# A change to a kernel

A Trainium2 kernel in raw Bass. Each change is traced through the code before it is run; then its result is given, and at the end why.

## The inputs

From the reference program:

~~~python
D_MODEL = 1024
BATCH = 1
SEQ = 256
DEPTH = 2
N_MIXERS = 2
N_GDN_LAYERS = (DEPTH + 1) // 2
N_SB_LAYERS = DEPTH // 2
GDN_HEAD_DIM = 128
GDN_QK_HEADS = D_MODEL // 128
GDN_V_HEADS = 2 * GDN_QK_HEADS
GDN_KEY_DIM = GDN_QK_HEADS * GDN_HEAD_DIM
GDN_VAL_DIM = GDN_V_HEADS * GDN_HEAD_DIM
GDN_CONV_K = 4
GDN_CONV_DIM = 2 * GDN_KEY_DIM + GDN_VAL_DIM
GDN_IN_DIM = GDN_CONV_DIM + GDN_VAL_DIM + 2 * GDN_V_HEADS
GDN_CHUNK = 64
SB_HEAD_DIM = 128
SB_HEADS = D_MODEL // SB_HEAD_DIM
SB_DIM = SB_HEADS * SB_HEAD_DIM
SB_BLOCK = 128
FF_DIM = 7 * D_MODEL // 2
N_EXPERTS = 8
TOP_K = 2
DEEPNORM_ALPHA = (2.0 * DEPTH) ** 0.25
DEEPNORM_BETA = (8.0 * DEPTH) ** -0.25
LN_EPS = 1e-5
RMS_EPS = 1e-6
kernel_name = 'hybrid_gdn_stickbreak_moe_deepnorm'
~~~

The reference program's inputs, by name, type and shape:

~~~text
x: float32 [1, 256, 1024]
gdn_w_in: float32 [1, 1024, 6176]
gdn_conv_w: float32 [1, 4, 4096]
gdn_a_log: float32 [1, 16]
gdn_dt_bias: float32 [1, 16]
gdn_norm_w: float32 [1, 128]
gdn_w_out: float32 [1, 2048, 1024]
sb_w_in: float32 [1, 1024, 3072]
sb_w_out: float32 [1, 1024, 1024]
ffn_w_gate: float32 [1, 1024, 3584]
ffn_w_up: float32 [1, 1024, 3584]
ffn_w_down: float32 [1, 3584, 1024]
moe_router: float32 [1, 1024, 8]
moe_w_gate: float32 [1, 8, 1024, 3584]
moe_w_up: float32 [1, 8, 1024, 3584]
moe_w_down: float32 [1, 8, 3584, 1024]
ln_g: float32 [2, 2, 1024]
ln_b: float32 [2, 2, 1024]
~~~

## The kernel

This version passes the check below. Parts that the changes do not touch are left out, as marked.

~~~python
from contextlib import ExitStack
import concourse.bass as bass
from concourse import mybir
ALU = mybir.AluOpType
ACT = mybir.ActivationFunctionType
AX_X = mybir.AxisListType.X
F32 = mybir.dt.float32
F32R = mybir.dt.float32r
I32 = mybir.dt.int32
ds = bass.ds
P = 128
SEQ = 256
NT = SEQ // P
D = 1024
KD = D // P
QK = 8
VH = 16
HPG = 4
QPG = HPG // 2
GROUPS = 2
# ... lines 21 to 24 left out
FF = 3584
FC = FF // 512
NE = 8
# ... lines 28 to 39 left out
A_UNITS = 24
OUT_UNITS = 8
FFN_UNITS = 6 * FC
SBIN_UNITS = 12
SBOUT_UNITS = 4
U_OUT = A_UNITS
U_FFN = U_OUT + OUT_UNITS
U_SBIN = U_FFN + FFN_UNITS
U_SBOUT = U_SBIN + SBIN_UNITS
U_MOE = U_SBOUT + SBOUT_UNITS
TURNS = VH // (GROUPS * HPG)
# ... lines 51 to 54 left out
class Stages:
    def __init__(self, sem, names, lead=False):
        self.sem = sem
        self.names = list(names)
        self.lead = len(self.names) if lead else 0
        assert len(set(self.names)) == len(self.names)
    def after(self, name, turn=0):
        return turn * len(self.names) + self.names.index(name) + 1 + self.lead
def hybrid_trunk(nc, x, gdn_w_in, gdn_conv_w, gdn_a_log, gdn_dt_bias, gdn_norm_w, gdn_w_out,
                 sb_w_in, sb_w_out, ffn_w_gate, ffn_w_up, ffn_w_down,
                 moe_router, moe_w_gate, moe_w_up, moe_w_down, ln_g, ln_b, out):
    with ExitStack() as ctx:
        def sb(name, shape, dt=F32, where=ctx):
            return where.enter_context(nc.sbuf_tensor(name, shape, dt))
        def sem(name):
            return ctx.enter_context(nc.semaphore(name))
# ... lines 71 to 73 left out
        X = sb("X", [P, NT, D])
        cst = sb("cst", [P, 7 + len(LEVELS), P])
        IDENT, LE, GT, LT, NGE, ONES, NONES = (cst[:, i, :] for i in range(7))
# ... lines 77 to 81 left out
        rw = sb("rw", [P, KD, NE])
        rwh = sb("rwh", [P, KD, NE], F32R)
        rwl = sb("rwl", [P, KD, NE], F32R)
        stats = sb("stats", [P, NT, 2, 6])
# ... lines 86 to 91 stand in the diff
        zs = sb("zs", [P, NT, VH * P], F32, gdn)
        kT = sb("kT", [P, QK, SEQ], F32, gdn)
# ... lines 94 to 101 left out
        ssq = sb("ssq", [P, 2 * QK, NT], F32, gdn)
        rsn = sb("rsn", [P, 2 * QK, NT], F32, gdn)
# ... lines 104 to 106 left out
        xT0h = sb("xT0h", [P, KD, SEQ], F32R, pa)
        xT0l = sb("xT0l", [P, KD, SEQ], F32R, pa)
# ... lines 109 to 112 left out
        E_ = sb("E_", [P, NT, HPG, P], F32, pc)
        ET = sb("ET", [P, NT, HPG, P], F32, pc)
        XB = sb("XB", [P, NT, HPG, P], F32, pc)
        DB = sb("DB", [P, NT, HPG, P], F32, pc)
        DTB = sb("DTB", [P, NT, HPG, P], F32, pc)
        CB = sb("CB", [P, NT, HPG, P], F32, pc)
# ... lines 119 to 128 left out
        oTh = sb("oTh", [P, VH, SEQ], F32R, po)
        oTl = sb("oTl", [P, VH, SEQ], F32R, po)
# ... lines 131 to 136 left out
        lnrow = sb("lnrow", [P, 2, D], F32, late)
        xTh = sb("xTh", [P, KD, SEQ], F32R, late)
        xTl = sb("xTl", [P, KD, SEQ], F32R, late)
# ... lines 140 to 167 left out
        rs = {n: sb("rs_" + n, [P, NT, 1], F32, fm) for n in
# ... lines 169 to 177 left out
        fm.close()
        raw_in = [sem(f"raw_in{i}") for i in range(RAW)]
        hi_done = sem("hi_done")
        lo_done = sem("lo_done")
        unit_used = sem("unit_used")
        x_in = sem("x_in")
        small_in = sem("small_in")
        cst_step = sem("cst_step")
        ln_in = sem("ln_in")
        out_done = sem("out_done")
        xt_pe, xt_hi, xt_lo = sem("xt_pe"), sem("xt_hi"), sem("xt_lo")
        A_pe = Stages(sem("A_pe"), ["t1A", "t1B", "t2A", "t2B"])
        A_act = Stages(sem("A_act"), ["preA", "c0A", "preB", "z", "siluA", "c0B", "tokA", "siluB", "tokB"], True)
        A_dve = Stages(sem("A_dve"), [f"{j}{m}{c}" for c in "AB" for j in (2, 1, 0) for m in range(4)])
        S_pe = Stages(sem("S_pe"), ["cw", "baT", "ba", "gc", "gl", "kT0", "kT1", "kT2", "kT3", "qT0", "qT1", "qT2", "qT3"])
# ... lines 193 to 199 left out
        C_pool = Stages(sem("C_pool"), ["G.0", "MB.0", "G.2", "MB.2", "MB.1", "MB.3", "G.1", "G.3"]
                        + [f"C{b}.{c}" for b in LEVELS for c in ln] + ["vb", "zn", "kd.0", "kd.1"])
        C_pe = Stages(sem("C_pe"), [f"{n}.{c}" for n in ("kk", "df", "dT", "T1") for c in ln]
                      + [f"{n}{b}.{c}" for b in inv for n in ("X", "U", "T") for c in ln if b < 64 or n != "T"]
                      + ["v0.0", "v0.1", "S.0", "O0.0", "S.1", "O0.1", "PK.0", "PQ.0", "PK.1", "PQ.1",
# ... lines 205 to 224 stand in the diff
        B_act = Stages(sem("B_act"), ["c0", "c1", "c2"], True)
        T_pe = Stages(sem("T_pe"), ["q", "k", "z", "R", "o"])
        T_act = Stages(sem("T_act"), ["q", "a", "e", "l", "p", "oh"])
        T_dve = Stages(sem("T_dve"), ["k", "sp", "m0", "m1", "mn", "n0", "n1", "ol"])
        R_pe = Stages(sem("R_pe"), ["lg", "rk"])
        R_act = Stages(sem("R_act"), ["rwh", "ex", "xh"])
# ... lines 231 to 244 left out
        def unit_hi(j):
            return w_hi[:, j % SPLIT, :]
        def unit_lo(j):
            return w_lo[:, j % SPLIT, :]
        def units(j, turn=0):
            return j + 6 * turn + 1 + CREDIT
        block = ctx.enter_context(nc.Block())
        @block.sync
        def _(sp):
            def load(j, turn, src, k):
# ... lines 255 to 261 stand in the diff
                        load(2 * c + half, i, cols(gdn_w_in[0], half, c0), 4)
            for u in range(OUT_UNITS):
                if u == 2:
                    sp.wait_ge(C_dve.sem, C_dve.after("o1.1", TURNS - 1))
# ... lines 266 to 292 left out
            sp.wait_ge(R_dve.sem, R_dve.after("ni"))
            n = sp.value_load(idi[0:1, 0:1], min_val=NE, max_val=NE + MAX_OVER)
            with sp.If(n > NE):
                with sp.Fori(NE, n) as r:
                    e = sp.value_load(idi[0:1, ds(r - (NE - 1), 1)], min_val=0, max_val=NE - 1)
# ... lines 298 to 306 stand in the diff
            pool.wait_ge(cst_step, 1)
            nc.gpsimd.affine_select(out=IDENT, in_=IDENT, compare_op=ALU.not_equal, fill=1.0, base=0, pattern=[[-1, P]],
# ... lines 309 to 345 left out
            with pool.Fori(0, TURNS) as i:
# ... lines 347 to 377 left out
                for grp in range(GROUPS):
                    pool.wait_ge(C_pe.sem, C_pe.after(f"U64.{2 * grp}", i))
                    kq = tok[:, ds(QK + 4 * i + QPG * grp, QPG), 0, :]
                    nc.gpsimd.tensor_tensor(Dc[2 * grp].rearrange("p (q r) d -> p q r d", r=2),
                                            kq.unsqueeze(2).broadcast_to([P, QPG, 2, P]),
                                            kdec[:, ds(8 * i + 4 * grp, HPG)].rearrange("p (q r) -> p q r", r=2)
# ... lines 384 to 394 stand in the diff
            act.sem_inc(A_act.sem, A_act.lead)
            act.sem_inc(B_act.sem, B_act.lead)
            act.sem_inc(C_act.sem, C_act.lead)
# ... lines 398 to 405 left out
            act.dma_start(rw[:], moe_router[0].rearrange("(k p) n -> p k n", p=P)).then_inc(small_in, 16)
            def hi(j, turn=0):
# ... lines 408 to 426 stand in the diff
            nc.scalar.activation(bah[:], baw, ACT.Copy).then_inc(S_act.sem, 1)
            nc.scalar.activation(rwh[:], rw[:], ACT.Copy).then_inc(R_act.sem, 1)
# ... lines 429 to 479 left out
            for h in range(QK):
                for t in range(NT):
                    last = nc.scalar.activation(kT[:, h, t * P:(t + 1) * P], tok[:, h, t, :], ACT.Square,
                                                accum_out=ssq[:, h, t:t + 1])
            last.then_inc(S_act.sem, 1)
            act.wait_ge(S_act.sem, S_act.after("sq"))
            act.wait_ge(S_dve.sem, S_dve.after("sq"))
# ... lines 487 to 502 left out
            with act.Fori(0, TURNS) as i:
# ... lines 504 to 510 left out
                for b in inv:
# ... lines 512 to 514 left out
                    for c in range(LANES):
                        if b < 64:
                            act.wait_ge(C_pe.sem, C_pe.after(f"T{b}.{c}", i))
                            nc.scalar.activation(flat(Dc[c]), ps[:, 4 + c, :], ACT.Copy).then_inc(C_act.sem, 1)
                for n, dst, bank in (("v0", Xc, 0), ("S", Cc, 1)):
                    for grp in range(GROUPS):
                        act.wait_ge(C_pe.sem, C_pe.after(f"{n}.{grp}", i))
                        nc.scalar.activation(flat(dst[2 * grp]), ps[:, 2 * grp + bank, :], ACT.Copy).then_inc(C_act.sem, 1)
# ... lines 523 to 546 stand in the diff
                    act.wait_ge(S["t"], n + 1)
                    nc.scalar.activation(hs[:], ps[:, g_bank:g_bank + tiles, :], ACT.Silu).then_inc(S["s"], 1)
                def hidden(n):
                    act.wait_ge(S["t"], n + 2)
                    nc.scalar.activation(hTh[:].rearrange("p t m d -> p t (m d)"), ps[:, t_bank:t_bank + tiles, :],
                                         ACT.Copy).then_inc(S["hh"], 1)
# ... lines 553 to 558 left out
                with act.Fori(0, FC - 1) as c:
# ... lines 560 to 562 left out
                    silu(done + c + 1, units(base + 5, turn + c))
                    hi(base + 9, turn + c)
                    hi(base + 10, turn + c)
# ... lines 566 to 579 stand in the diff
                for c, (bank, ahead) in enumerate(((4, (2, 3)), (6, (4,)), (0, (5, 6)))):
                    for j in ahead:
                        hi(U_SBIN + j, i)
                    act.wait_ge(unit_used, units(U_SBIN + 2 * c + 1, i))
                    nc.scalar.activation(qkv[:, :, ds(i * 1536 + c * 512, 512)], ps[:, bank:bank + 2, :], ACT.Copy)\
                      .then_inc(B_act.sem, 1)
                hi(U_SBIN + 7, i)
            for grp in range(2):
# ... lines 588 to 592 left out
                nc.scalar.activation(spl[:], spl[:], ACT.Exp, scale=-1.0).then_inc(T_act.sem, 1)
# ... lines 594 to 596 left out
                nc.scalar.activation(att[:], att[:], ACT.Exp).then_inc(T_act.sem, 1)
                act.wait_ge(T_pe.sem, T_pe.after("o", grp))
# ... lines 599 to 606 stand in the diff
            nc.scalar.activation(rs["ex"][:], rs["df"][:], ACT.Exp).then_inc(R_act.sem, 1)
            nc.scalar.activation(Xh[:], X[:], ACT.Copy).then_inc(R_act.sem, 1)
            def gathered(r):
                act.wait_ge(K_pe.sem, K_pe.after("hi", r))
                nc.scalar.activation(xeh[:].rearrange("p k s -> p (k s)"), ps[:, 5:7, :].rearrange("p b n -> p (b n)"),
                                     ACT.Copy).then_inc(K_act.sem, 1)
# ... lines 613 to 630 left out
        def _(pe):
            pe.sem_inc(unit_used, CREDIT)
            pe.sem_inc(C_pe.sem, C_pe.lead)
            for S in (dense, moe):
                pe.sem_inc(S["t"], 1)
            def split3(o, lh, ll, rh, rl, start, stop):
# ... lines 637 to 651 stand in the diff
                        for k in range(2):
                            w = slice(k * D + half * 512, k * D + half * 512 + 512)
# ... lines 654 to 672 stand in the diff
                for m in range(4):
                    for t in range(NT):
# ... lines 675 to 678 left out
            def to_tokens(c, i):
                pe.wait_ge(A_act.sem, A_act.after("silu" + "AB"[c], i))
                for t in range(NT):
                    for m in range(4):
                        last = nc.tensor.transpose(ps[:, 4 + 2 * c + t, m * P:(m + 1) * P], cacc[:, c, m, t * P:(t + 1) * P],
                                                   IDENT)
# ... lines 685 to 694 stand in the diff
                    pe.wait_ge(S_dve.sem, S_dve.after("bal"))
                    for k in range(KD):
                        last = split3(ps[0:32, 6, 0:SEQ], bah[:, k, :], bal[:, k, :], xT0h[:, k, :], xT0l[:, k, :],
# ... lines 698 to 745 left out
            with pe.Fori(0, TURNS) as i:
# ... lines 747 to 815 left out
                for grp in range(GROUPS):
                    c0 = 2 * grp
                    pe.wait_ge(C_dve.sem, C_dve.after(f"r.{grp}", i))
                    heads(c0 + 1, lambda h: DTc[c0 + 1][:, h, :], lambda h: Cc[c0 + 1][:, h, :])
                for grp in range(GROUPS):
                    c0 = 2 * grp
# ... lines 822 to 845 stand in the diff
                    wide(j + 2, turn, 0, u_banks, xh, xl)
                    wide(j + 3, turn, 1, u_banks, xh, xl)
# ... lines 848 to 851 left out
                    for t in tiles:
                        for m in range(4):
# ... lines 854 to 864 stand in the diff
                        nc.tensor.matmul(ps[:, bank + half, :], zeros[:, 0:P], zeros[:], start=True, stop=True)
                with pe.Fori(0, FC - 1) as c:
# ... lines 867 to 885 stand in the diff
                    if grp and part:
                        pe.wait_ge(T_act.sem, T_act.after("oh", 0))
# ... lines 888 to 917 left out
            pe.wait_ge(T_act.sem, T_act.after("oh", 1))
            pe.wait_ge(T_dve.sem, T_dve.after("ol", 1))
# ... lines 920 to 931 stand in the diff
            last.then_inc(R_pe.sem, 1)
            pe.wait_ge(R_dve.sem, R_dve.after("mask"))
# ... lines 934 to 952 left out
            pe.wait_ge(R_act.sem, R_act.after("xh"))
            pe.wait_ge(R_dve.sem, R_dve.after("xl"))
# ... lines 955 to 958 left out
                pe.wait_ge(K_dve.sem, K_dve.after("l0", r))
# ... lines 960 to 965 left out
                pe.wait_ge(K_act.sem, K_act.after("hi", r + 1))
                pe.wait_ge(K_dve.sem, K_dve.after("l7", r + 1))
# ... lines 968 to 975 left out
        def _(dve):
            V = nc.vector
            dve.sem_inc(lo_done, CREDIT)
            dve.sem_inc(C_dve.sem, C_dve.lead)
            dve.sem_inc(added, 1)
            for S in (dense, moe):
                dve.sem_inc(S["h"], 1)
                dve.sem_inc(S["hl"], 1)
# ... lines 984 to 1018 stand in the diff
            V.tensor_tensor(bal[:], baw, bah[:].bitcast(F32), ALU.subtract).then_inc(S_dve.sem, 1)
            dve.wait_ge(R_act.sem, R_act.after("rwh"))
            V.tensor_tensor(rwl[:], rw[:], rwh[:].bitcast(F32), ALU.subtract).then_inc(R_dve.sem, 1)
# ... lines 1022 to 1055 left out
            dve.wait_ge(S_dve.sem, S_dve.after("b1"))
# ... lines 1057 to 1062 left out
            dve.wait_ge(S_dve.sem, S_dve.after("sp"))
# ... lines 1064 to 1073 left out
            dve.wait_ge(S_act.sem, S_act.after("sd"))
            V.reciprocal(rsn[:], rsn[:]).then_inc(S_dve.sem, 1)
            dve.wait_ge(S_dve.sem, S_dve.after("rs"))
# ... lines 1077 to 1088 left out
            with dve.Fori(0, TURNS) as i:
# ... lines 1090 to 1120 left out
                def o(grp, t):
                    return tok[:, ds(16 + 8 * i + HPG * grp, HPG), t, :]
# ... lines 1123 to 1129 left out
                for grp in range(GROUPS):
                    r = Cc[2 * grp + 1]
                    dve.wait_ge(C_pe.sem, C_pe.after(f"PK.{grp}", i))
                    V.tensor_tensor(r, heads(4 + 2 * grp), per_head(beg1, grp), ALU.mult).then_inc(C_dve.sem, 1)
                for grp in range(GROUPS):
# ... lines 1135 to 1140 stand in the diff
                     .then_inc(C_dve.sem, 1)
                for grp in range(GROUPS):
# ... lines 1143 to 1171 stand in the diff
                    dve.wait_ge(S["s"], n + 2)
                    V.tensor_tensor(hs[:], hs[:], ps[:, u_bank:u_bank + tiles, :], ALU.mult).then_inc(S["h"], 1)
# ... lines 1174 to 1183 left out
                with dve.Fori(0, FC - 1) as c:
                    for j in (6, 7, 8, 9):
                        lo(base + j, turn + c)
                    hidden(done + c + 1, units(base + 7, turn + c))
                    lo(base + 10, turn + c)
# ... lines 1189 to 1201 stand in the diff
            for grp in range(2):
                for_diag = LT.unsqueeze(1).broadcast_to([P, 4, P])
# ... lines 1204 to 1208 left out
                dve.wait_ge(T_dve.sem, T_dve.after("sp", grp))
# ... lines 1210 to 1214 left out
                for w in (slice(0, P), slice(SEQ, 384)):
                    V.tensor_tensor(att[:, :, w], att[:, :, w], for_diag, ALU.mult).then_inc(T_dve.sem, 1)
                dve.wait_ge(T_act.sem, T_act.after("oh", grp))
                V.tensor_tensor(aTl[:, 4 * grp:4 * grp + 4, :], ps[:, 4:8, 0:SEQ],
# ... lines 1219 to 1227 stand in the diff
            def experts(v):
                return v.broadcast_to([P, NT, NE])
# ... lines 1230 to 1282 left out
            dve.wait_ge(R_act.sem, R_act.after("xh"))
            step("xl", V.tensor_tensor(Xl[:], X[:], Xh[:].bitcast(F32), ALU.subtract))
# ... lines 1285 to 1290 left out
                dve.wait_ge(K_pe.sem, K_pe.after("lo", r))
# ... lines 1292 to 1296 left out
            with dve.Fori(0, n) as r:
# ... lines 1298 to 1307 left out
                for t in range(NT):
                    V.scalar_tensor_tensor(out=X[:, t], in0=ps[:, 4 + 2 * t:6 + 2 * t, :].rearrange("p b n -> p (b n)"),
# ... lines 1310 to 1316 stand in the diff
    import numpy as np
    import concourse.bacc as bacc
# ... lines 1319 to 1329 left out
~~~

## The check

Each version is built for the chip and then run in the instruction-level simulator with its race detector on. The run must end, and the outputs must be finite and agree with the reference within bounds. A version can fail by a data race, a semaphore race, a deadlock, NaN or inf, wrong values, a read of memory that it has not written, or a refusal by the build. The simulator fills memory that was never written with NaN and refuses most reads of bytes that still belong to an earlier tile. The race detector takes semaphore waits and drains, with what follows from them, as order. Queue order serves between TensorE's matmuls and transposes, except in the row-tile case below; on another engine it does not order a compute instruction's write after an earlier compute instruction's read, whatever the distance. It also counts as data races, when nothing orders them, two engines on one PSUM bank and 32-partition quadrant, reads included; two matmuls from different row tiles of one tiling mode into one bank and quadrant; and two Pool instructions in which different Q7 cores both read or both write the same 16 partitions, the cores being counted from each operand's start partition. A wait on an engine's compute instruction covers its earlier compute instructions. Most reads of SBUF or PSUM bytes last written under another tensor's name are refused, padding included.

## Change 1, to the kernel above

~~~diff
--- before.py
+++ after.py
@@ -86,6 +86,7 @@
         mv = sb("mv", [P, NT, 2])
         sdev = sb("sdev", [P, NT, 1])
         rstd = sb("rstd", [P, NT, 1])
+        warm = sb("warm", [P, 4, 1])
         ps = ctx.enter_context(nc.psum_tensor("ps", [P, 8, 512], F32))
         gdn = ExitStack()
         tok = sb("tok", [P, 32, NT, P], F32, gdn)
@@ -205,20 +206,22 @@
                          "v1.0", "v1.1", "AV.0", "AV.1"], True)
         C_act = Stages(sem("C_act"), ["cq"] + [f"{n}.{c}" for n in ("e", "eT") for c in ln]
                        + [f"{n}{b}.{c}" for b in inv for n in ("x", "d") for c in ln if b < 64 or n != "d"]
-                       + [f"{n}.{g}" for n in ("v0s", "Ss", "v1s") for g in range(GROUPS)], True)
+                       + [f"{n}.{g}" for n in ("v0s", "Ss", "v1s", "sq1") for g in range(GROUPS)], True)
         C_dve = Stages(sem("C_dve"), ["ck"] + [f"{n}.{c}" for c in ln for n in ("L1", "L")]
                        + [f"A1.{c}" for c in ln] + [f"{n}.{c}" for c in ln for n in ("d1", "dt1")]
                        + [f"u2.{c}" for c in ln] + [f"A.{c}" for c in ln]
                        + [f"u{b}.{c}" for b in inv[1:] for c in ln]
-                       + [f"{n}.{g}" for n in ("o0", "r1", "r", "o1a", "o1") for g in range(GROUPS)], True)
+                       + [f"{n}.{g}" for n in ("o0", "r1", "r", "sq0", "o1a", "o1") for g in range(GROUPS)], True)
         O_pe, O_act, O_dve, O_pool = (Stages(sem(n), s) for n, s in (
-            ("O_pe", [f"t{q}" for q in range(8)]),
-            ("O_act", ["sq", "sd"] + [f"h{q}" for q in range(8)]),
-            ("O_dve", ["sq", "rs", "n", "z"] + [f"l{q}" for q in range(8)]),
+            ("O_pe", [f"t{c}" for c in range(8)]),
+            ("O_act", ["sd"] + [f"h{c}" for c in range(8)]),
+            ("O_dve", ["rs", "g0", "g1", "l0", "g2", "l1", "g3", "l2", "g4", "l3", "g5", "l4", "l5", "l6", "l7"]),
             ("O_pool", ["n", "z"])))
-        ln_dve = [Stages(sem(f"ln_dve{k}"), [f"{n}{t}" for t in range(NT) for n in ("r", "sa", "sb", "ag") if n != "r" or k < 3]
-                         + [f"{n}{t}" for t in range(NT) for n in ("rc", "n", "g", "b")]) for k in range(4)]
+        ln_dve = [Stages(sem(f"ln_dve{k}"), [n for n in ("r0", "sa0", "sb0", "ag0", "r1", "rc0", "g0", "b0",
+                                                         "sa1", "sb1", "ag1", "rc1", "g1", "b1") if n[0] != "r" or n[1] == "c" or k < 3])
+                  for k in range(4)]
         ln_act = [Stages(sem(f"ln_act{k}"), ["sd0", "sd1"]) for k in range(4)]
+        y_done = sem("y_done")
         names = ("t", "s", "hh", "h", "hl")
         dense = {n: sem("dense_" + n) for n in names}
         moe = {n: sem("moe_" + n) for n in names}
@@ -255,7 +258,8 @@
                 sp.wait_ge(lo_done, units(j - RAW, turn))
                 sp.dma_start(raw[:, j % RAW, :].rearrange("p (k n) -> p k n", k=k), src)\
                   .then_inc(raw_in[j % RAW], 16)
-            sp.dma_start(X[:], x[0].rearrange("(t p) d -> p t d", p=P)).then_inc(x_in, 16)
+            for t in range(NT):
+                sp.dma_start(X[:, t], x[0, t * P:(t + 1) * P, :]).then_inc(x_in, 16)
             with sp.Fori(0, 4) as i:
                 for c, c0 in enumerate((i * 1024, i * 1024 + 512, i * 512 + Z0)):
                     for half in range(2):
@@ -298,9 +302,10 @@
                     expert(FC * r, e)
             for half in range(2):
                 load(U_MOE + half, FC * n, cols(wg_all, half, 0), 4)
-            sp.wait_ge(ln_dve[3].sem, ln_dve[3].after("b1"))
-            sp.dma_start(out[0].rearrange("(t p) d -> p t d", p=P), X[:]).then_inc(out_done, 16)
-            sp.wait_ge(out_done, 16)
+            for t in range(NT):
+                sp.wait_ge(ln_dve[3].sem, ln_dve[3].after(f"b{t}"))
+                sp.dma_start(out[0, t * P:(t + 1) * P, :], X[:, t]).then_inc(out_done, 16)
+            sp.wait_ge(out_done, 16 * NT)
         @block.gpsimd
         def _(pool):
             nc.gpsimd.memset(IDENT, 0.0).then_inc(cst_step, 1)
@@ -384,11 +389,11 @@
                                             .unsqueeze(3).broadcast_to([P, QPG, 2, P]), ALU.mult).then_inc(C_pool.sem, 1)
             pool.wait_ge(O_dve.sem, O_dve.after("rs"))
             pool.wait_ge(C_pool.sem, C_pool.after("zn", TURNS - 1))
-            o1 = tok[:, 16:32, 1, :]
-            nc.gpsimd.tensor_tensor(o1, o1, rsn[:, :, 1].unsqueeze(2).broadcast_to([P, VH, P]), ALU.mult)\
+            v = tok[:, 28:32]
+            nc.gpsimd.tensor_tensor(v, v, rsn[:, 12:16].unsqueeze(3).broadcast_to([P, 4, NT, P]), ALU.mult)\
               .then_inc(O_pool.sem, 1)
             pool.wait_ge(O_pool.sem, O_pool.after("n"))
-            nc.gpsimd.tensor_tensor(o1, o1, zs[:, 1, :].rearrange("p (h d) -> p h d", d=P), ALU.mult)\
+            nc.gpsimd.tensor_tensor(v, v, zs[:, :, 12 * P:].rearrange("p t (h d) -> p h t d", d=P), ALU.mult)\
               .then_inc(O_pool.sem, 1)
         @block.scalar
         def _(act):
@@ -408,19 +413,24 @@
                 act.wait_ge(raw_in[j % RAW], 16 * (turn + j // RAW + 1))
                 act.wait_ge(unit_used, units(j - SPLIT, turn))
                 nc.scalar.activation(unit_hi(j), raw[:, j % RAW, :], ACT.Copy).then_inc(hi_done, 1)
-            def transposed(k, th, bank):
-                for q in range(4):
-                    act.wait_ge(xt_pe, 4 * k + q + 1)
-                    nc.scalar.activation(th[:, 2 * q:2 * q + 2, :].rearrange("p a b -> p (a b)"), ps[:, bank + q, :],
+            def transposed(k, t, th, bank):
+                for half in range(2):
+                    act.wait_ge(xt_pe, 4 * k + 2 * t + half + 1)
+                    nc.scalar.activation(th[:, 4 * half:4 * half + 4, t * P:(t + 1) * P],
+                                         ps[:, bank + 2 * t + half, :].rearrange("p (k s) -> p k s", s=P),
                                          ACT.Copy).then_inc(xt_hi, 1)
-            def layer_norm(k):
+            def layer_norm(k, th=None, bank=None):
+                nc.scalar.activation(warm[:, k], rw[:, 0, 0:1], ACT.Sqrt, scale=0.0)
                 for t in range(NT):
                     act.wait_ge(ln_dve[k].sem, ln_dve[k].after(f"ag{t}"))
                     nc.scalar.activation(sdev[:, t], mv[:, t, 1:2], ACT.Sqrt, bias=LN_EPS).then_inc(ln_act[k].sem, 1)
+                    if th is not None:
+                        transposed(k + 1, t, th, bank)
             def load_ln(k):
                 act.dma_start(lnrow[:, 0, :], ln_g[k // 2, k % 2].partition_broadcast(P)).then_inc(ln_in, 16)
                 act.dma_start(lnrow[:, 1, :], ln_b[k // 2, k % 2].partition_broadcast(P)).then_inc(ln_in, 16)
-            transposed(0, xT0h, 0)
+            for t in range(NT):
+                transposed(0, t, xT0h, 4)
             hi(0)
             hi(1)
             act.wait_ge(small_in, SMALL)
@@ -523,24 +533,27 @@
                 for grp in range(GROUPS):
                     act.wait_ge(C_pe.sem, C_pe.after(f"v1.{grp}", i))
                     nc.scalar.activation(flat(Xc[2 * grp + 1]), ps[:, 2 * grp + 1, :], ACT.Copy).then_inc(C_act.sem, 1)
-            act.wait_ge(C_dve.sem, C_dve.after("o1.1", TURNS - 1))
-            act.wait_ge(C_pe.sem, C_pe.after("AV.1", TURNS - 1))
-            for h in range(VH):
-                last = nc.scalar.activation((XB, DB)[h // 8][:, (h // 4) % 2, h % 4, :], tok[:, 16 + h, 1, :], ACT.Square,
-                                            accum_out=ssq[:, h, 1:2])
-            last.then_inc(O_act.sem, 1)
-            act.wait_ge(O_act.sem, O_act.after("sq"))
-            act.wait_ge(O_dve.sem, O_dve.after("sq"))
+                for grp, scratch in enumerate((E_[:, 1], CB[:, 0])):
+                    act.wait_ge(C_dve.sem, C_dve.after(f"o1.{grp}", i))
+                    for h in range(HPG):
+                        n = 8 * i + HPG * grp + h
+                        last = nc.scalar.activation(scratch[:, h, :], tok[:, ds(16 + n, 1), 1, :]
+                                                    .rearrange("p a d -> p (a d)"), ACT.Square,
+                                                    accum_out=ssq[:, ds(n, 1), 1:2].rearrange("p a b -> p (a b)"))
+                    last.then_inc(C_act.sem, 1)
+            act.wait_ge(C_dve.sem, C_dve.after("sq0.1", TURNS - 1))
+            act.wait_ge(C_act.sem, C_act.after("sq1.1", TURNS - 1))
             nc.scalar.activation(rsn[:], ssq[:], ACT.Sqrt, scale=1.0 / P, bias=RMS_EPS).then_inc(O_act.sem, 1)
-            for q in range(8):
-                act.wait_ge(O_pe.sem, O_pe.after(f"t{q}"))
-                nc.scalar.activation(oTh[:, 2 * q:2 * q + 2, :].rearrange("p a b -> p (a b)"), ps[:, q, :], ACT.Copy)\
+            for c in range(8):
+                if c > 3:
+                    hi(U_OUT + c - 2)
+                act.wait_ge(O_pe.sem, O_pe.after(f"t{c}"))
+                nc.scalar.activation(oTh[:, 2 * c:2 * c + 2, :].rearrange("p a b -> p (a b)"), ps[:, 4 + c % 4, :], ACT.Copy)\
                   .then_inc(O_act.sem, 1)
-            act.wait_ge(O_pe.sem, O_pe.after("t7"))
             load_ln(0)
-            for u in range(OUT_UNITS):
-                hi(U_OUT + 2 + u)
-            layer_norm(0)
+            for u in range(6, OUT_UNITS + 2):
+                hi(U_OUT + u)
+            layer_norm(0, xTh, 4)
             def ffn(base, turn, S, done, tiles, g_bank, t_bank, hs, hTh):
                 def silu(n, gate):
                     act.wait_ge(unit_used, gate)
@@ -566,14 +579,12 @@
                     hi(base + 11, turn + c)
                     hidden(done + c + 1)
                 return turn + FC - 1
-            transposed(1, xTh, 4)
             act.wait_ge(ln_dve[0].sem, ln_dve[0].after("b1"))
             load_ln(1)
             end = ffn(U_FFN, 0, dense, 0, NT, 0, 2, hs0, hTh0)
             hi(U_FFN + 6, end)
             hi(U_FFN + 7, end)
-            layer_norm(1)
-            transposed(2, xTh, 0)
+            layer_norm(1, xTh, 0)
             act.wait_ge(ln_dve[1].sem, ln_dve[1].after("b1"))
             load_ln(2)
             with act.Fori(0, 2) as i:
@@ -599,8 +610,7 @@
                 nc.scalar.activation(aTh[:, 4 * grp:4 * grp + 4, :], ps[:, 4:8, 0:SEQ], ACT.Copy).then_inc(T_act.sem, 1)
             for u in range(SBOUT_UNITS):
                 hi(U_SBOUT + 2 + u)
-            layer_norm(2)
-            transposed(3, xTh, 4)
+            layer_norm(2, xTh, 4)
             act.wait_ge(ln_dve[2].sem, ln_dve[2].after("b1"))
             load_ln(3)
             act.wait_ge(R_dve.sem, R_dve.after("df"))
@@ -637,15 +647,27 @@
                 nc.tensor.matmul(o, lh, rh, start=start, stop=False, skip_group_check=True)
                 nc.tensor.matmul(o, lh, rl, start=False, stop=False, skip_group_check=True)
                 return nc.tensor.matmul(o, ll, rh, start=False, stop=stop, skip_group_check=True)
+            def wide_tile(j, half, bank, t, xh, xl):
+                for k in range(4):
+                    kk, w = half * 4 + k, slice(k * 512, (k + 1) * 512)
+                    last = split3(ps[:, bank, :], xh[:, kk, t * P:(t + 1) * P], xl[:, kk, t * P:(t + 1) * P],
+                                  unit_hi(j)[:, w], unit_lo(j)[:, w], kk == 0, kk == KD - 1)
+                return last
             def wide(j, turn, half, banks, xh, xl):
                 pe.wait_ge(lo_done, units(j, turn))
                 for t, bank in enumerate(banks):
-                    for k in range(4):
-                        kk, w = half * 4 + k, slice(k * 512, (k + 1) * 512)
-                        last = split3(ps[:, bank, :], xh[:, kk, t * P:(t + 1) * P], xl[:, kk, t * P:(t + 1) * P],
-                                      unit_hi(j)[:, w], unit_lo(j)[:, w], kk == 0, kk == KD - 1)
+                    last = wide_tile(j, half, bank, t, xh, xl)
                 return last.then_inc(unit_used, 1)
-            def deep(j, turn, banks, lhs, start, stop):
+            def wide_first(j, k, banks, xh, xl):
+                for t, bank in enumerate(banks):
+                    for half in range(2):
+                        pe.wait_ge(xt_lo, 4 * k + 2 * t + half + 1)
+                        if t == 0:
+                            pe.wait_ge(lo_done, units(j + half))
+                        last = wide_tile(j + half, half, bank, t, xh, xl)
+                        if t == NT - 1:
+                            last.then_inc(unit_used, 1)
+            def deep(j, turn, banks, lhs, start, stop, final=False):
                 pe.wait_ge(lo_done, units(j, turn))
                 for t, bank in enumerate(banks):
                     for half in range(2):
@@ -654,19 +676,19 @@
                             lh, ll = lhs(t, k)
                             last = split3(ps[:, bank + half, :], lh, ll, unit_hi(j)[:, w], unit_lo(j)[:, w],
                                           start and k == 0, stop and k == 1)
+                    if final and t == 0:
+                        last.then_inc(y_done, 1)
                 return last.then_inc(unit_used, 1)
-            def transpose_x(bank):
-                for q in range(4):
-                    for k in range(2):
-                        for t in range(NT):
-                            c = (2 * q + k) * P
-                            last = nc.tensor.transpose(ps[:, bank + q, k * SEQ + t * P:k * SEQ + t * P + P],
-                                                       X[:, t, c:c + P], IDENT)
-                    last.then_inc(xt_pe, 1)
+            def transpose_x(bank, sem, value):
+                for t in range(NT):
+                    pe.wait_ge(sem, value(t))
+                    for half in range(2):
+                        for k in range(4):
+                            c = (4 * half + k) * P
+                            last = nc.tensor.transpose(ps[:, bank + 2 * t + half, k * P:(k + 1) * P], X[:, t, c:c + P], IDENT)
+                        last.then_inc(xt_pe, 1)
             pe.wait_ge(cst_step, CST_IDENT)
-            pe.wait_ge(x_in, 16)
-            transpose_x(0)
-            pe.wait_ge(xt_lo, 4)
+            transpose_x(4, x_in, lambda t: 16 * (t + 1))
             def to_channels(c, i):
                 pe.wait_ge(A_act.sem, A_act.after("pre" + "AB"[c], i))
                 pe.wait_ge(A_act.sem, A_act.after("tok" + "AB"[c], i - 1))
@@ -685,10 +707,12 @@
                 last.then_inc(A_pe.sem, 1)
             def project(i, first=False):
                 pe.wait_ge(A_act.sem, A_act.after("z", i - 1))
-                wide(0, i, 0, (0, 1), xT0h, xT0l)
-                if not first:
+                if first:
+                    wide_first(0, 0, (0, 1), xT0h, xT0l)
+                else:
+                    wide(0, i, 0, (0, 1), xT0h, xT0l)
                     to_tokens(0, i - 1)
-                wide(1, i, 1, (0, 1), xT0h, xT0l)
+                    wide(1, i, 1, (0, 1), xT0h, xT0l)
                 if first:
                     pe.wait_ge(small_in, SMALL)
                     nc.tensor.transpose(ps[:, 5, 0:P], cwr, IDENT).then_inc(S_pe.sem, 1)
@@ -822,24 +846,34 @@
                     pe.wait_ge(C_act.sem, C_act.after(f"v1s.{grp}", i))
                     heads(c0, lambda h: ETc[c0 + 1][:, h, :], lambda h: Xc[c0 + 1][:, h, :])
             pe.wait_ge(C_dve.sem, C_dve.after("o1.1", TURNS - 1))
-            pe.wait_ge(O_dve.sem, O_dve.after("z"))
-            pe.wait_ge(O_pool.sem, O_pool.after("z"))
-            for c in range(8):
-                for h in range(2):
-                    for t in range(NT):
-                        o = h * SEQ + t * P
-                        last = nc.tensor.transpose(ps[:, c, o:o + P], tok[:, 16 + 2 * c + h, t, :], IDENT)
-                last.then_inc(O_pe.sem, 1)
-            pe.wait_ge(O_dve.sem, O_dve.after("l7"))
-            for u in range(OUT_UNITS):
-                deep(U_OUT + u, 0, (0, 2), lambda t, k: (oTh[:, 2 * u + k, t * P:(t + 1) * P],
-                                                         oTl[:, 2 * u + k, t * P:(t + 1) * P]), u == 0, u == OUT_UNITS - 1)
+            for c in range(8 + 3):
+                if c < 8:
+                    if c < 6:
+                        pe.wait_ge(O_dve.sem, O_dve.after(f"g{c}"))
+                    else:
+                        pe.wait_ge(O_pool.sem, O_pool.after("z"))
+                    if c > 3:
+                        pe.wait_ge(O_dve.sem, O_dve.after(f"l{c - 4}"))
+                    for h in range(2):
+                        for t in range(NT):
+                            o = h * SEQ + t * P
+                            last = nc.tensor.transpose(ps[:, 4 + c % 4, o:o + P], tok[:, 16 + 2 * c + h, t, :], IDENT)
+                    last.then_inc(O_pe.sem, 1)
+                u = c - 3
+                if u >= 0:
+                    pe.wait_ge(O_dve.sem, O_dve.after(f"l{u}"))
+                    deep(U_OUT + u, 0, (0, 2), lambda t, k: (oTh[:, 2 * u + k, t * P:(t + 1) * P],
+                                                             oTl[:, 2 * u + k, t * P:(t + 1) * P]),
+                         u == 0, u == OUT_UNITS - 1, u == OUT_UNITS - 1)
             def ffn(base, turn, S, done, xh, xl, hs, hTh, hTl, g_banks, u_banks, t_banks, y_banks, before_last=None):
                 tiles = range(len(g_banks))
                 def chunk(j, turn, n, down):
                     pe.wait_ge(S["s"], n + 1)
-                    wide(j, turn, 0, g_banks, xh, xl)
-                    wide(j + 1, turn, 1, g_banks, xh, xl)
+                    if len(tiles) == NT and not down:
+                        wide_first(j, 1, g_banks, xh, xl)
+                    else:
+                        wide(j, turn, 0, g_banks, xh, xl)
+                        wide(j + 1, turn, 1, g_banks, xh, xl)
                     pe.wait_ge(S["h"], n + 1)
                     if u_banks == t_banks:
                         pe.wait_ge(S["hl"], n + 1)
@@ -854,11 +888,12 @@
                             last = nc.tensor.transpose(ps[:, t_banks[t], m * P:(m + 1) * P], hs[:, t, m * P:(m + 1) * P],
                                                        IDENT)
                     last.then_inc(S["t"], 1)
-                def down_units(j, turn, n):
+                def down_units(j, turn, n, final=False):
                     pe.wait_ge(S["hl"], n + 1)
                     for half in range(2):
                         deep(j + half, turn, y_banks,
-                             lambda t, k: (hTh[:, t, 2 * half + k, :], hTl[:, t, 2 * half + k, :]), False, False)
+                             lambda t, k: (hTh[:, t, 2 * half + k, :], hTl[:, t, 2 * half + k, :]), False, False,
+                             final and half == 1)
                 chunk(base, turn, done, False)
                 for bank in y_banks:
                     for half in range(2):
@@ -867,19 +902,21 @@
                     chunk(base + 4, turn + c, done + c + 1, True)
                 if before_last:
                     before_last()
-                down_units(base + 4, turn + FC - 1, done + FC)
-            pe.wait_ge(ln_dve[0].sem, ln_dve[0].after("b1"))
-            transpose_x(4)
-            pe.wait_ge(xt_lo, 8)
+                down_units(base + 4, turn + FC - 1, done + FC, len(tiles) == NT)
+            def normalized(k):
+                return ln_dve[k].sem, lambda t: ln_dve[k].after(f"b{t}")
+            transpose_x(4, *normalized(0))
             ffn(U_FFN, 0, dense, 0, xTh, xTl, hs0, hTh0, hTl0, (0, 1), (2, 3), (2, 3), (4, 6))
-            pe.wait_ge(ln_dve[1].sem, ln_dve[1].after("b1"))
-            transpose_x(0)
-            pe.wait_ge(xt_lo, 12)
-            with pe.Fori(0, 2) as i:
+            transpose_x(0, *normalized(1))
+            wide_first(U_SBIN, 2, (4, 5), xTh, xTl)
+            def sb_chunks(i, first):
                 for c, bank in enumerate((4, 6, 0)):
-                    pe.wait_ge(B_act.sem, B_act.after(f"c{c}", i - 1))
-                    wide(U_SBIN + 2 * c, i, 0, (bank, bank + 1), xTh, xTl)
-                    wide(U_SBIN + 2 * c + 1, i, 1, (bank, bank + 1), xTh, xTl)
+                    if c >= first:
+                        pe.wait_ge(B_act.sem, B_act.after(f"c{c}", i - 1))
+                        wide(U_SBIN + 2 * c, i, 0, (bank, bank + 1), xTh, xTl)
+                        wide(U_SBIN + 2 * c + 1, i, 1, (bank, bank + 1), xTh, xTl)
+            sb_chunks(0, 1)
+            sb_chunks(1, 0)
             pe.wait_ge(B_act.sem, B_act.after("c2", 1))
             for grp in range(2):
                 for part, b0 in ((0, 0), (1, 4)):
@@ -920,12 +957,11 @@
             for u in range(SBOUT_UNITS):
                 deep(U_SBOUT + u, 0, (0, 2), lambda t, k: (aTh[:, 2 * u + k, t * P:(t + 1) * P],
                                                            aTl[:, 2 * u + k, t * P:(t + 1) * P]),
-                     u == 0, u == SBOUT_UNITS - 1)
-            pe.wait_ge(ln_dve[2].sem, ln_dve[2].after("b1"))
-            transpose_x(4)
-            pe.wait_ge(xt_lo, 16)
+                     u == 0, u == SBOUT_UNITS - 1, u == SBOUT_UNITS - 1)
+            transpose_x(4, *normalized(2))
             pe.wait_ge(R_dve.sem, R_dve.after("rwl"))
             for t in range(NT):
+                pe.wait_ge(xt_lo, 12 + 2 * (t + 1))
                 for k in range(KD):
                     last = split3(ps[:, 0, t * NE:(t + 1) * NE], xTh[:, k, t * P:(t + 1) * P], xTl[:, k, t * P:(t + 1) * P],
                                   rwh[:, k, :], rwl[:, k, :], k == 0, k == KD - 1)
@@ -984,35 +1020,51 @@
             def lo(j, turn=0):
                 dve.wait_ge(hi_done, j + 6 * turn + 1)
                 V.tensor_tensor(unit_lo(j), raw[:, j % RAW, :], unit_hi(j).bitcast(F32), ALU.subtract).then_inc(lo_done, 1)
-            def transposed(k, th, tl, bank):
-                for q in range(4):
-                    dve.wait_ge(xt_hi, 4 * k + q + 1)
-                    v = slice(2 * q, 2 * q + 2)
-                    V.tensor_tensor(tl[:, v, :].rearrange("p a b -> p (a b)"), ps[:, bank + q, :],
-                                    th[:, v, :].rearrange("p a b -> p (a b)").bitcast(F32), ALU.subtract).then_inc(xt_lo, 1)
-            def layer_norm(k, y_bank):
+            def transposed(k, t, th, tl, bank):
+                for half in range(2):
+                    dve.wait_ge(xt_hi, 4 * k + 2 * t + half + 1)
+                    v = (slice(None), slice(4 * half, 4 * half + 4), slice(t * P, (t + 1) * P))
+                    V.tensor_tensor(tl[v], ps[:, bank + 2 * t + half, :].rearrange("p (k s) -> p k s", s=P),
+                                    th[v].bitcast(F32), ALU.subtract).then_inc(xt_lo, 1)
+            def layer_norm(k, y_bank, y_unit, th=None, tl=None, bank=None):
                 L, A = ln_dve[k], ln_act[k]
-                for t in range(NT):
+                def residual(t):
                     if y_bank is not None:
+                        if t == 0:
+                            dve.wait_ge(y_done, k + 1)
+                        else:
+                            dve.wait_ge(unit_used, units(y_unit))
                         V.scalar_tensor_tensor(out=X[:, t], in0=X[:, t], scalar=ALPHA,
                                                in1=ps[:, y_bank + 2 * t:y_bank + 2 * t + 2, :].rearrange("p b n -> p (b n)"),
                                                op0=ALU.mult, op1=ALU.add).then_inc(L.sem, 1)
+                def statistics(t):
+                    if y_bank is not None:
                         dve.wait_ge(L.sem, L.after(f"r{t}"))
                     for h in range(2):
                         V.bn_stats(stats[:, t, h, :], X[:, t, h * 512:(h + 1) * 512]).then_inc(L.sem, 1)
                     dve.wait_ge(L.sem, L.after(f"sb{t}"))
                     V.bn_aggr(mv[:, t, :], stats[:, t]).then_inc(L.sem, 1)
-                dve.wait_ge(ln_in, 32 * (k + 1))
-                for t in range(NT):
+                def scaled(t):
                     dve.wait_ge(A.sem, A.after(f"sd{t}"))
                     V.reciprocal(rstd[:, t], sdev[:, t]).then_inc(L.sem, 1)
-                    dve.wait_ge(L.sem, L.after(f"rc{t}"))
-                    V.tensor_scalar(X[:, t], X[:, t], mv[:, t, 0:1], rstd[:, t], ALU.subtract, ALU.mult).then_inc(L.sem, 1)
-                    dve.wait_ge(L.sem, L.after(f"n{t}"))
-                    V.tensor_tensor(X[:, t], X[:, t], lnrow[:, 0, :], ALU.mult).then_inc(L.sem, 1)
+                    V.scalar_tensor_tensor(out=X[:, t], in0=X[:, t], scalar=mv[:, t, 0:1], in1=lnrow[:, 0, :],
+                                           op0=ALU.subtract, op1=ALU.mult).then_inc(L.sem, 1)
                     dve.wait_ge(L.sem, L.after(f"g{t}"))
-                    V.tensor_tensor(X[:, t], X[:, t], lnrow[:, 1, :], ALU.add).then_inc(L.sem, 1)
-            transposed(0, xT0h, xT0l, 0)
+                    V.scalar_tensor_tensor(out=X[:, t], in0=X[:, t], scalar=rstd[:, t], in1=lnrow[:, 1, :],
+                                           op0=ALU.mult, op1=ALU.add).then_inc(L.sem, 1)
+                residual(0)
+                statistics(0)
+                residual(1)
+                dve.wait_ge(ln_in, 32 * (k + 1))
+                scaled(0)
+                statistics(1)
+                if th is not None:
+                    transposed(k + 1, 0, th, tl, bank)
+                scaled(1)
+                if th is not None:
+                    transposed(k + 1, 1, th, tl, bank)
+            for t in range(NT):
+                transposed(0, t, xT0h, xT0l, 4)
             lo(0)
             lo(1)
             dve.wait_ge(S_act.sem, S_act.after("bah"))
@@ -1135,6 +1187,14 @@
                     r = Cc[2 * grp + 1]
                     dve.wait_ge(C_dve.sem, C_dve.after(f"r1.{grp}", i))
                     V.tensor_tensor(r, o(grp, 1), r, ALU.subtract).then_inc(C_dve.sem, 1)
+                for grp, scratch in enumerate((E_[:, 0], DTB[:, 0])):
+                    dve.wait_ge(C_dve.sem, C_dve.after(f"o0.{grp}", i))
+                    for h in range(HPG):
+                        n = 8 * i + HPG * grp + h
+                        v = tok[:, ds(16 + n, 1), 0, :].rearrange("p a d -> p (a d)")
+                        last = V.tensor_tensor_reduce(scratch[:, h, :], v, v, 1.0, 0.0, ALU.mult, ALU.add,
+                                                      ssq[:, ds(n, 1), 0:1].rearrange("p a b -> p (a b)"))
+                    last.then_inc(C_dve.sem, 1)
                 for grp in range(GROUPS):
                     dve.wait_ge(C_pe.sem, C_pe.after(f"v1.{grp}", i))
                     V.tensor_tensor(Cc[2 * grp + 1], heads(5 + 2 * grp), per_head(eg1, grp), ALU.mult)\
@@ -1143,29 +1203,30 @@
                     dve.wait_ge(C_pe.sem, C_pe.after(f"AV.{grp}", i))
                     dve.wait_ge(C_dve.sem, C_dve.after(f"o1a.{grp}", i))
                     V.tensor_tensor(o(grp, 1), Cc[2 * grp + 1], heads(2 * grp), ALU.add).then_inc(C_dve.sem, 1)
-            dve.wait_ge(C_dve.sem, C_dve.after("o1.1", TURNS - 1))
-            for h in range(VH):
-                v = tok[:, 16 + h, 0, :]
-                last = V.tensor_tensor_reduce((E_, ET)[h // 8][:, (h // 4) % 2, h % 4, :], v, v, 1.0, 0.0, ALU.mult, ALU.add,
-                                              ssq[:, h, 0:1])
-            last.then_inc(O_dve.sem, 1)
             dve.wait_ge(O_act.sem, O_act.after("sd"))
             V.reciprocal(rsn[:], rsn[:]).then_inc(O_dve.sem, 1)
             dve.wait_ge(O_dve.sem, O_dve.after("rs"))
             dve.wait_ge(C_pool.sem, C_pool.after("zn", TURNS - 1))
-            o0 = tok[:, 16:32, 0, :]
-            V.tensor_tensor(o0, o0, rsn[:, :, 0].unsqueeze(2).broadcast_to([P, VH, P]), ALU.mult).then_inc(O_dve.sem, 1)
-            dve.wait_ge(O_dve.sem, O_dve.after("n"))
-            V.tensor_tensor(o0, o0, zs[:, 0, :].rearrange("p (h d) -> p h d", d=P), ALU.mult).then_inc(O_dve.sem, 1)
+            def gated(c):
+                for h in (2 * c, 2 * c + 1):
+                    for t in range(NT):
+                        v = tok[:, 16 + h, t, :]
+                        last = V.scalar_tensor_tensor(out=v, in0=v, scalar=rsn[:, h, t:t + 1], in1=zs[:, t, h * P:(h + 1) * P],
+                                                      op0=ALU.mult, op1=ALU.mult)
+                last.then_inc(O_dve.sem, 1)
+            gated(0)
             for c in range(8):
+                if c + 1 < 6:
+                    gated(c + 1)
+                if c > 3:
+                    lo(U_OUT + c - 2)
                 dve.wait_ge(O_act.sem, O_act.after(f"h{c}"))
                 v = slice(2 * c, 2 * c + 2)
-                V.tensor_tensor(oTl[:, v, :].rearrange("p a b -> p (a b)"), ps[:, c, :],
+                V.tensor_tensor(oTl[:, v, :].rearrange("p a b -> p (a b)"), ps[:, 4 + c % 4, :],
                                 oTh[:, v, :].rearrange("p a b -> p (a b)").bitcast(F32), ALU.subtract).then_inc(O_dve.sem, 1)
-            for u in range(OUT_UNITS):
-                lo(U_OUT + 2 + u)
-            dve.wait_ge(unit_used, units(U_OUT + OUT_UNITS - 1))
-            layer_norm(0, 0)
+            for u in range(6, OUT_UNITS + 2):
+                lo(U_OUT + u)
+            layer_norm(0, 0, U_OUT + OUT_UNITS - 1, xTh, xTl, 4)
             def ffn(base, turn, S, done, tiles, u_bank, t_bank, hs, hTh, hTl):
                 def hidden(n, up):
                     dve.wait_ge(unit_used, up)
@@ -1189,13 +1250,10 @@
                     lo(base + 11, turn + c)
                     hidden_lo(done + c + 1)
                 return turn + FC - 1
-            transposed(1, xTh, xTl, 4)
             end = ffn(U_FFN, 0, dense, 0, NT, 2, 2, hs0, hTh0, hTl0)
             lo(U_FFN + 6, end)
             lo(U_FFN + 7, end)
-            dve.wait_ge(unit_used, units(U_FFN + FFN_UNITS - 1))
-            layer_norm(1, 4)
-            transposed(2, xTh, xTl, 0)
+            layer_norm(1, 4, U_FFN + FFN_UNITS - 1, xTh, xTl, 0)
             with dve.Fori(0, 2) as i:
                 for j in range(2, 8):
                     lo(U_SBIN + j, i)
@@ -1219,9 +1277,7 @@
                                 aTh[:, 4 * grp:4 * grp + 4, :].bitcast(F32), ALU.subtract).then_inc(T_dve.sem, 1)
             for u in range(SBOUT_UNITS):
                 lo(U_SBOUT + 2 + u)
-            dve.wait_ge(unit_used, units(U_SBOUT + SBOUT_UNITS - 1))
-            layer_norm(2, 0)
-            transposed(3, xTh, xTl, 4)
+            layer_norm(2, 0, U_SBOUT + SBOUT_UNITS - 1, xTh, xTl, 4)
             def step(name, ins):
                 ins.then_inc(R_dve.sem, 1)
                 dve.wait_ge(R_dve.sem, R_dve.after(name))
@@ -1310,7 +1366,7 @@
                                            scalar=gates[:, t, ds(r, 1)], in1=X[:, t], op0=ALU.mult, op1=ALU.add)\
                      .then_inc(added, 1)
             dve.wait_ge(added, NT * n + 1)
-            layer_norm(3, None)
+            layer_norm(3, None, None)
 _INS = ["x", "gdn_w_in", "gdn_conv_w", "gdn_a_log", "gdn_dt_bias", "gdn_norm_w", "gdn_w_out", "sb_w_in", "sb_w_out",
         "ffn_w_gate", "ffn_w_up", "ffn_w_down", "moe_router", "moe_w_gate", "moe_w_up", "moe_w_down", "ln_g", "ln_b"]
 def kernel(**inputs):
~~~

### Trace

1. Inventory, in diff order.
   - `warm` [P,4,1] is new.
   - `C_act` gains sq1.g, `C_dve` gains sq0.g, and the `O_act`, `O_dve` and `ln_dve` lists change. `y_done` is new.
   - SP: X arrives by two DMAs, both on `x_in`. The output leaves by two DMAs on `out_done`.
   - Pool gates only tok 28:32.
   - ACT: `transposed` goes per token tile and half, inside `layer_norm`. A dummy Sqrt is added, squares move into the turn loop, and oT copies use banks 4-7.
   - PE: `wide_tile`, `wide_first`, `deep(final)`, per-tile `transpose_x`, an interleaved out projection, unrolled SB chunks, and per-tile router waits.
   - DVE: per-tile layer norm, sq0 in the loop, `gated` per head pair.

2. Stage order. The DVE layer norm issues r0, sa0, sb0, ag0, r1, rc0, g0, b0, sa1, sb1, ag1, rc1, g1, b1, as listed. For k=3 the filter drops only r0 and r1, because "rc" is kept by `n[1] == "c"`. `O_dve` issues rs, g0, then g1 l0, g2 l1, g3 l2, g4 l3, g5 l4, l5, l6, l7, which agrees with its list. `C_dve` issues r, sq0, o1a, o1, and `C_act` issues v1s, sq1; both agree.

3. Input load. `sp.dma_start(X[:, t], ...).then_inc(x_in, 16)` runs for t=0 and t=1 with no wait between. The reader is `pe.wait_ge(sem, value(t))` with value 16*(t+1). At t=0 PE waits for 16, then transposes X[:,0]. Question: does 16 mean that DMA 0 landed? Each DMA's increment is made of pieces from up to 16 engines. The Trainium skill's DMA page says that with two DMAs in flight on one semaphore, a wait for the first's count can pass on the second's early completions; it asks for one semaphore per in-flight transfer, and says that two DMAs on one queue are not ordered. With 15 pieces from DMA 0 and one from DMA 1, the value is 16 while part of X[:,0] is missing. The removed code had one DMA and one wait of 16. No printed line waits between the two issues, so the fault stands: different increments can meet the wait for 16.

4. The other shared DMA semaphores. `out_done` is waited only at 16*NT=32, the total of both. `ln_in` is waited at 32*(k+1), both loads of a pair, and the next pair is issued after `b1`. `raw_in` has one semaphore per slot. Only the `x_in` wait asks for a partial total.

5. `xt` counts. Each k gives four increments, 4k+2t+half+1. First pass: 1..4; k=1: 5..8; k=3: 13..16. The router's wait `12 + 2 * (t + 1)` is 14, then 16, both halves of each tile. ACT reads a bank, then DVE reads it after `xt_hi`, so that pair is ordered.

6. Layer norm across engines. ACT runs sd0, transposed t0, sd1. DVE runs b0, ag1, transposed t0, then waits for sd1. PE transposes tile 0 after b0 and tile 1 after b1. ACT's tile 0 needs only b0 and PE, and DVE's needs only ACT, so no cycle forms. `rstd` is read after the wait on g, whose count covers rc. PE writes banks 0,1 in `wide_first` after xt_lo 5, which follows r0 and r1 on DVE, so those reads are over.

7. `y_done` comes on the last tile-0 matmul. The TensorE page states that matmuls complete in program order, so banks y..y+1 are complete then; tile 1 uses two other banks. r1 waits for `units(y_unit)`. The values are 1, 2, 3 for k=0, 1, 2. The expert FFN has `len(tiles) == NT` false by its separate tile set, and k=3 does not wait.

8. `wide_first` holds two units, j and j+1, and increments `unit_used` once each in tile 1. ACT and DVE convert both ahead of each use: hi(0) and hi(1), U_OUT+8 and +9, U_FFN+6 and +7 at `end`. Does the SB start lose a wait? At i=0 the removed c0 wait was met by the lead of 3. Banks 4,5 were last read by r0 of k=1, which precedes xt_lo 9.

9. Out projection. PE at c=4 waits for g4 and l0 before rewriting bank 4, then does t4, then u=1 after l1. ACT's hi(U_OUT+2) at c=4 needs a unit released by u=0, which PE does at c=3 after l0. At c=7, hi(U_OUT+5) needs at most u=3, done at c=6. At c=8, u=5 needs l5 and lo(5), both earlier on DVE. The chain moves forward, taking the two-unit lookahead as the least SPLIT.

10. Gating. DVE heads 0-11 feed c=0..5; Pool heads 12-15 (tok 28:32) feed c=6,7 after Pool z. zs 12*P onward rearranges to [P,4,NT,P], equal to v. Sqrt waits for sq0.1 and sq1.1 of the last turn, so squares finish before the in-place gate. `load_ln(0)` still follows t7, awaited in the loop.

11. Scratch in the loop: E_[:,0] and DTB[:,0] by DVE, E_[:,1] and CB[:,0] by ACT. For E_[:,0], ACT's wait on o1.0 covers sq0.0 before the next turn. The lane-to-buffer map is left out, so other owners cannot be checked here. `ssq` is rewritten after S_act sd, which DVE awaited before its loop.

12. `warm` reads `rw` after `small_in` was awaited on ACT, and writes its own column per k. It adds 16 bytes per partition; the total cannot be formed.

13. Weighing. The bank and counter changes checked on the printed lines close. The partial wait on `x_in` does not: two unordered DMAs feed one semaphore, and PE reads X[:,0] at 16. It is met at the start of the kernel and is present by construction on every schedule. The detector should report a semaphore race there; stale X data would be the same fault seen as a data race. The residual doubt is whether the check separates the two transfers.

Verdict before the run: it fails with a semaphore race (chance of passing: 22 in 100).

### Result

The version failed with a semaphore race.

~~~text
SemaphoreRace: PE (I-2064) waits for semaphore $109 x_in >= 16, which can be met by SP (I-52) (incremented it to 16) and also by SP (I-53) (incremented it to 32): on hardware the wait may pass after either.
~~~

## Trying a fix

Step 3 already found this fault. SP (I-52) and SP (I-53) are the two loads of `X[:, t]`, which bring `x_in` to 16 and 32 in program order. PE (I-2064) asks for 16, which either can supply. A repair must give each load its own semaphore.

~~~diff
--- before.py
+++ after.py
@@ -183,4 +183,5 @@
         unit_used = sem("unit_used")
         x_in = sem("x_in")
+        x_in1 = sem("x_in1")
         small_in = sem("small_in")
         cst_step = sem("cst_step")
@@ -260,5 +261,5 @@
                   .then_inc(raw_in[j % RAW], 16)
             for t in range(NT):
-                sp.dma_start(X[:, t], x[0, t * P:(t + 1) * P, :]).then_inc(x_in, 16)
+                sp.dma_start(X[:, t], x[0, t * P:(t + 1) * P, :]).then_inc((x_in, x_in1)[t], 16)
             with sp.Fori(0, 4) as i:
                 for c, c0 in enumerate((i * 1024, i * 1024 + 512, i * 512 + Z0)):
@@ -680,7 +681,7 @@
                         last.then_inc(y_done, 1)
                 return last.then_inc(unit_used, 1)
-            def transpose_x(bank, sem, value):
+            def transpose_x(bank, sems, value):
                 for t in range(NT):
-                    pe.wait_ge(sem, value(t))
+                    pe.wait_ge(sems[t], value(t))
                     for half in range(2):
                         for k in range(4):
@@ -689,5 +690,5 @@
                         last.then_inc(xt_pe, 1)
             pe.wait_ge(cst_step, CST_IDENT)
-            transpose_x(4, x_in, lambda t: 16 * (t + 1))
+            transpose_x(4, (x_in, x_in1), lambda t: 16)
             def to_channels(c, i):
                 pe.wait_ge(A_act.sem, A_act.after("pre" + "AB"[c], i))
@@ -905,5 +906,5 @@
                 down_units(base + 4, turn + FC - 1, done + FC, len(tiles) == NT)
             def normalized(k):
-                return ln_dve[k].sem, lambda t: ln_dve[k].after(f"b{t}")
+                return [ln_dve[k].sem] * NT, lambda t: ln_dve[k].after(f"b{t}")
             transpose_x(4, *normalized(0))
             ffn(U_FFN, 0, dense, 0, xTh, xTl, hs0, hTh0, hTl0, (0, 1), (2, 3), (2, 3), (4, 6))
~~~

Each input semaphore now has one increment of 16, so a wait for 16 on `x_in` or `x_in1` can be met only by its own tile's load. The per-tile start is kept, and the layer-norm calls wait for the same counts as before. One more semaphore is needed. The larger risk is a fault hidden so far, most likely in the scratch buffers inside the turn loop, whose other owners are left out. Chance of passing: 72 in 100.

The patched version passed the check.

The patched version passed, in the simulator and not on a chip. The patch cures the fault: each load has its own semaphore, and PE waits for the full 16 of the tile it transposes. The per-tile start is kept; the cost is one semaphore. The sentence before the run that a repair must give each load its own semaphore was too strict: PE could wait for 32 on `x_in` before its first transpose, or SP could wait for 16 before it issues the second load. The first would give up the per-tile start, and the second would keep the two loads from being in flight together. The list in `return [ln_dve[k].sem] * NT, ...` leaves the layer-norm waits as they were. The forecast's worry about scratch buffers, a guess at left-out lines, met no report in this run.

## Why change 1 failed

A wait may be met only by the increments it is meant to count. By the Trainium skill's DMA page, a DMA's 16 is made of pieces from engines that finish independently, so two DMAs in flight on one semaphore can reach 16 before the first has landed. A single DMA and a single wait for 16 protected these lines before the change.

On a chip. That page reports stale reads observed on trn2 from this pattern, so a chip would be at risk too. This kernel's failure on a chip is not run.

The trace in hindsight. The verdict before the run was right. Step 3 decided it, and step 4 rightly set `out_done` apart, since its wait is for the full 16 * NT = 32, after both DMAs. The failing run settled the doubt in step 13 about whether the check separates the two transfers. Step 9 assumed the two-unit lookahead, as the value of `SPLIT` is left out, and step 11 left the lane-to-buffer map open. The patched version ran through both places with no report, which shows neither value.

To carry over. When one DMA is split into several on the same semaphore, check every wait for a part of the total. Such a wait is safe when the later DMA's increments are ordered after the wait, or after the increments that the wait counts. Otherwise wait for the whole total, order the DMAs, or give each its own semaphore.
